# A change to a kernel

A Trainium2 kernel in Tile. Each change is traced through the code before it is run; then its result is given, and at the end why.

## The inputs

From the reference program:

~~~python
D_MODEL = 1024
BATCH = 1
SEQ = 256
DEPTH = 2
ROPE_THETA = 10000.0
NORM_EPS = 1e-6
Q_BLOCK = 128
A_HEADS = 8
A_NOPE = 64
A_ROPE = 32
A_KV_RANK = 128
A_V_DIM = 64
A_SCALE = (A_NOPE + A_ROPE) ** -0.5
IDX_HEADS = 8
IDX_DIM = 64
TOPK_MAX = 256
B_HEADS = 4
B_QK_DIM = 64
B_V_DIM = 2 * B_QK_DIM
C_HEADS = 16
C_GROUPS = 4
C_HPG = C_HEADS // C_GROUPS
C_DIM = 64
CMP_LEN = 32
CMP_STRIDE = 16
CMP_HIDDEN = 128
SEL_BLOCK = 64
SEL_TOPN = 16
WINDOW = 512
C_Q_BLOCK = 16
D_FF = -(-8 * D_MODEL // (3 * 256)) * 256
EVEN_SPLITS = [A_HEADS * A_NOPE, A_HEADS * A_ROPE, A_KV_RANK, A_ROPE, IDX_HEADS * IDX_DIM, IDX_DIM, IDX_HEADS,
               B_HEADS * 2 * B_QK_DIM, B_HEADS * 2 * B_QK_DIM, B_HEADS * B_V_DIM]
EVEN_IN = sum(EVEN_SPLITS)
ODD_SPLITS = [C_HEADS * C_DIM] + [C_GROUPS * C_DIM] * 6 + [C_HEADS * 3]
ODD_IN = sum(ODD_SPLITS)
kernel_name = 'hybrid_dsa_diff_nsa_trunk'
_drawn_inputs = setup_inputs
def setup_inputs(seed: int = 0) -> dict:
    key = jax.random.key(seed)
    k = jax.random.split(key, 19)
    n_even = (DEPTH + 1) // 2
    n_odd = DEPTH // 2
    out_gain = (2 * DEPTH) ** -0.5
    return {
        'x': jax.random.normal(k[0], (BATCH, SEQ, D_MODEL), jnp.float32),
        'norm_mix': _gain(k[1], (DEPTH, D_MODEL)),
        'norm_ffn': _gain(k[2], (DEPTH, D_MODEL)),
        'norm_final': _gain(k[3], (D_MODEL,)),
        'ev_w_in': _w(k[4], (n_even, D_MODEL, EVEN_IN), D_MODEL),
        'ev_kv_gain': _gain(k[5], (n_even, A_KV_RANK)),
        'ev_w_uk': _w(k[6], (n_even, A_HEADS, A_NOPE, A_KV_RANK), A_KV_RANK),
        'ev_w_uv': _w(k[7], (n_even, A_HEADS, A_KV_RANK, A_V_DIM), A_KV_RANK),
        'ev_lambda': 0.1 * jax.random.normal(k[8], (n_even, 4, B_QK_DIM), jnp.float32),
        'ev_subln': _gain(k[9], (n_even, B_V_DIM)),
        'ev_w_out': _w(k[10], (n_even, D_MODEL, D_MODEL), D_MODEL, out_gain),
        'od_w_in': _w(k[11], (n_odd, D_MODEL, ODD_IN), D_MODEL),
        'od_cmp_pe': 0.1 * jax.random.normal(k[12], (n_odd, 2, CMP_LEN, C_DIM), jnp.float32),
        'od_cmp_w1': _w(k[13], (n_odd, 2, CMP_LEN * C_DIM, CMP_HIDDEN), CMP_LEN * C_DIM),
        'od_cmp_w2': _w(k[14], (n_odd, 2, CMP_HIDDEN, C_DIM), CMP_HIDDEN),
        'od_w_out': _w(k[15], (n_odd, D_MODEL, D_MODEL), D_MODEL, out_gain),
        'ffn_w_gate': _w(k[16], (DEPTH, D_MODEL, D_FF), D_MODEL),
        'ffn_w_up': _w(k[17], (DEPTH, D_MODEL, D_FF), D_MODEL),
        'ffn_w_down': _w(k[18], (DEPTH, D_FF, D_MODEL), D_FF, out_gain),
    }
def setup_inputs(seed=0):
    import zlib
    import numpy as np
    out = dict(_drawn_inputs(seed))
    spreads = {}
    factors = {'norm_mix': 3.728,
     'norm_ffn': 4.942,
     'norm_final': 9.046,
     'ev_kv_gain': 8.0,
     'ev_subln': 8.0,
     'od_cmp_pe': 14.114}
    for name, (base, spread) in spreads.items():
        noise = np.random.default_rng([zlib.crc32(name.encode()), seed]).standard_normal(out[name].shape)
        drawn = base * np.exp(spread * noise) if base else spread * noise
        out[name] = __import__('jax').numpy.asarray(drawn.astype(out[name].dtype))
    for name, factor in factors.items():
        out[name] = (out[name] * factor).astype(out[name].dtype)
    return out
~~~

## The kernel

This version passes the check below. Parts that the changes do not touch are left out, as marked.

~~~python
import math
import numpy as np
import concourse.bass as bass
from concourse import mybir
F32 = mybir.dt.float32
F32R = mybir.dt.float32r
BF16 = mybir.dt.bfloat16
AF = mybir.ActivationFunctionType
ALU = mybir.AluOpType
AX = mybir.AxisListType
PSUM = bass.MemoryType.PSUM
D = 1024
T = 256
P = 128
NT = T // P
KD = D // P
DFF = 2816
KF = DFF // P
EPS = 1e-6
NEG = -1e30
TAKEN = -3e38
TOPK = 64
WARM = 9
EV_CHUNKS = [328, 416, 384, 384, 512, 512, 512]
OD_CHUNKS = [304, 256, 512, 512, 512, 512]
FF_CHUNKS = [256] * 11
WCOLS = 1024
def in_tiles(chunks):
    return [(2, w) for w in chunks for _ in range(KD // 2)]
def ff_kk(w):
    return WCOLS // w
def layer_tiles(chunks):
    tiles = in_tiles(chunks) + [(1, D)] * KD
    for w in FF_CHUNKS:
        tiles += [(ff_kk(w), w)] * (2 * KD // ff_kk(w))
    return tiles + [(1, D)] * KF
C_ID = 0
C_MASK = C_ID + P
C_ROPE = C_MASK + T
ROPE_W = 64 + 64 + 32 + 32
C_CMP = C_ROPE + NT * ROPE_W
C_BM = C_CMP + NT * 16
C_END = C_BM + 8
LEAD_W = EV_CHUNKS[0]
LEAD = [(0,), (1,), (2, 3), (4, 5), (6, 7)]
def lead_cols(ks):
    return (KD if ks[0] == 0 else 0) + len(ks) * (T + LEAD_W)
V_MIX0, V_FFN0, V_MIX1, V_FFN1, V_FIN = (i * D for i in range(5))
V_KV = 5 * D
V_SUB = V_KV + P
V_LAM = V_SUB + P
V_END = V_LAM + 256
W1_N = 2 * 16 * P
W2_O = W1_N
PE_O = W2_O + 3 * 64
CW_N = PE_O + 32
class Weights:
    def __init__(self, tc, pool, rpool, lead, flats, specs, ahead, bufs, spare):
        self.tc, self.pool, self.rpool, self.ahead, self.bufs, self.spare = tc, pool, rpool, ahead, bufs, spare
        self.queue = [(None, 2, LEAD_W) for _ in lead]
        self.raw = list(lead)
        for flat, tiles in zip(flats, specs):
            off = 0
            for kk, w in tiles:
                n = kk * w
                self.queue.append((flat[off : off + P * n].rearrange("(p c) -> p c", p=P), kk, w))
                off += P * n
        self.ready = []
        self.used = 0
    def load(self, upto):
        while len(self.raw) < min(upto, len(self.queue)):
            src, kk, w = self.queue[len(self.raw)]
            raw = self.spare(len(self.raw)) or self.rpool.tile([P, WCOLS], F32, tag="raw", bufs=self.bufs[0], name="w_raw")
            self.tc.keep_in_program_order(self.tc.nc.sync.dma_start(raw[:, : kk * w], src))
            self.raw.append([raw[:, : kk * w]])
    def prepare(self, upto, behind=False):
        nc = self.tc.nc
        while len(self.ready) < min(upto, len(self.queue)):
            i = len(self.ready)
            self.load(i + 1)
            raw = self.raw[i]
            self.raw[i] = None
            _, kk, w = self.queue[i]
            n = kk * w
            hi = self.pool.tile([P, WCOLS], F32R, tag="hi", bufs=self.bufs[1], name="w_hi")
            lo = self.pool.tile([P, WCOLS], F32R, tag="lo", bufs=self.bufs[1], name="w_lo")
            o = 0
            for part in raw:
                c = slice(o, o + part.shape[-1])
                act = nc.scalar.activation(hi[:, c], part, AF.Copy)
                if behind:
                    self.tc.keep_in_program_order(act)
                nc.vector.tensor_sub(lo[:, c], part, hi[:, c])
                o = c.stop
            self.ready.append((hi[:, :n].rearrange("p (k c) -> p k c", k=kk), lo[:, :n].rearrange("p (k c) -> p k c", k=kk)))
    def next(self, hold=1):
        i = self.used
        self.used += 1
        self.prepare(i + 1 + max(0, self.ahead - (hold - 1)))
        got = self.ready[i]
        self.ready[i] = None
        return got
def trunk(tc, x, lead, w0, w1, sm0, cw, vec, cst, out, dbg=None):
    nc = tc.nc
    V, A, G, TE = nc.vector, nc.scalar, nc.gpsimd, nc.tensor
    from contextlib import ExitStack
    ctx = ExitStack()
    base = ctx.enter_context(tc.tile_pool(name="base", bufs=1, side="right"))
    rpool = ctx.enter_context(tc.tile_pool(name="rpool", bufs=1, side="right"))
    ap = ctx.enter_context(tc.tile_pool(name="acts", bufs=1, side="right"))
    wpool = ctx.enter_context(tc.tile_pool(name="wpool", bufs=1, side="left"))
    wide_pool = ctx.enter_context(tc.tile_pool(name="widep", bufs=1, side="left"))
    psum = ctx.enter_context(tc.tile_pool(name="psum", bufs=1, space=PSUM))
    def mm_bank(name):
        return psum.tile([P, 512], F32, tag="mm", bufs=4, name=name)
    def s_bank(name):
        return psum.tile([P, 512], F32, tag="s", bufs=2, name=name)
    def t_bank(name):
        return psum.tile([P, 512], F32, tag="tp", bufs=2, name=name)
    def nat(name):
        return ap.tile([P, 512], F32, tag="nat", bufs=4, name=name)
    tiles = [layer_tiles(EV_CHUNKS), layer_tiles(OD_CHUNKS)]
    def spare(i):
        lead = 0 if i < len(tiles[0]) else 5
        i -= len(tiles[0]) if lead else 0
        n = sum(KD // 2 for _ in (EV_CHUNKS, OD_CHUNKS)[bool(lead)])
        if i % 5 == 4 and lead <= i < n - 2:
            return ap.tile([P, D], F32, tag="gain", bufs=1, name="w_raw")
        return None
    lead_pool = tc.tile_pool(name="leadp", bufs=1, side="left", reuse_waits="tile")
    lp_ = lead_pool.__enter__()
    pieces = []
    off = 0
    for i, ks in enumerate(LEAD):
        n = lead_cols(ks)
        pieces.append((ks, lp_.tile([P, n], F32, tag=f"lead{i}", name="lead"), lead[off : off + P * n].rearrange("(p c) -> p c", p=P)))
        off += P * n
    lead_x, lead_w = [None] * KD, [[] for _ in range(KD // 2)]
    gcol = pieces[0][1][:, :KD]
    lead_pairs = [None] + [tile[:, : 2 * T] for _, tile, _ in pieces[2:]]
    for ks, tile, _ in pieces:
        o = KD if ks[0] == 0 else 0
        for j, k in enumerate(ks):
            lead_x[k] = tile[:, o + j * T : o + (j + 1) * T]
        o += len(ks) * T
        lead_w[ks[0] // 2].append(tile[:, o : o + len(ks) * LEAD_W])
    W = Weights(tc, wpool, rpool, lead_w, [w0, w1], [tiles[0][KD // 2 :], tiles[1]], ahead=4, bufs=(4, 7), spare=spare)
    xs = [base.tile([P, D], F32, tag=f"x{t}", name=f"x{t}") for t in range(NT)]
    con = base.tile([P, C_END], F32, tag="con", name="con")
    small = base.tile([P, V_END - V_KV], F32, tag="small", name="small")
    gains = {}
    def new_gain(off):
        gains[off] = ap.tile([P, D], F32, tag="gain", bufs=1, name="gain")
    def load_gain(off, q, c=slice(0, D)):
        return q.dma_start(gains[off][:, c], vec[off + c.start : off + c.stop].partition_broadcast(P))
    def gain(off):
        new_gain(off)
        tc.keep_in_program_order(load_gain(off, nc.sync))
    half_pow = base.tile([P, 8], F32, tag="half", name="half")
    V.memset(half_pow, -0.5)
    A.activation(half_pow[:, 7:8], half_pow[:, 6:7], AF.Copy)
    pin = tc.keep_in_program_order
    one = base.tile([P, 1], F32, tag="one", name="one")
    V.memset(one, 1.0)
    warm = ap.tile([P, 512], BF16, tag="sq", bufs=2, name="warm")
    V.memset(warm, 0.0)
    wb = s_bank("warm_ps")
    for i in range(WARM):
        TE.matmul(wb, warm[:, :P], warm, start=i == 0, stop=i == WARM - 1)
    def load_x(t, h):
        c = slice(512 * h, 512 * h + 512)
        pin(nc.sync.dma_start(xs[t][:, c], x[t * P : (t + 1) * P, c]))
    for _, tile, src in pieces:
        pin(nc.sync.dma_start(tile, src))
    W.load(KD // 2 + 1)
    pin(nc.sync.dma_start(con, cst))
    W.load(KD // 2 + 3)
    pin(nc.sync.dma_start(small, vec[V_KV:V_END].partition_broadcast(P)))
    W.load(KD // 2 + 6)
    ident = con[:, C_ID : C_ID + P]
    def mask(t):
        return con[:, C_MASK + (1 - t) * P : C_MASK + T]
    def tab(t, d):
        o = C_ROPE + t * ROPE_W + (0 if d == 64 else 128)
        return con[:, o : o + d], con[:, o + d : o + 2 * d]
    def evac(dst, src):
        A.activation(dst, src, AF.Copy)
    def rsqrt_eps(dst, ms):
        n = dst.shape[-1]
        V.tensor_scalar(dst, ms, EPS, None, op0=ALU.add)
        G.tensor_tensor(dst, dst, half_pow[:, :n], op=ALU.pow)
    def rsqrt_sum(dst, ms):
        V.tensor_scalar(dst, ms[:, 0:1], ms[:, 1:2], EPS, op0=ALU.add, op1=ALU.add)
        G.tensor_tensor(dst, dst, half_pow[:, :1], op=ALU.pow)
    def small_tile(n, tag, bufs=4):
        return ap.tile([P, n], F32, tag=tag, bufs=bufs, name=tag)
    def new_aT(pool):
        return [[pool.tile([P, KD, P], F32R, tag="aT", bufs=2 * NT, name="aT") for _ in range(2)] for _ in range(NT)]
    def new_wide():
        w = wide_pool.tile([P, KD, 2, T], F32R, tag="aW", name="aW")
        return w, [[w[:, :, z, t * P : (t + 1) * P] for z in range(2)] for t in range(NT)]
    def split(hi, lo, src):
        A.activation(hi, src, AF.Copy)
        V.tensor_sub(lo, src, hi)
    def split_T(dst, k0, src, n, behind=False):
        pt = t_bank("pt_a").rearrange("p (k c) -> p k c", k=4)
        for i in range(n):
            mmi = TE.transpose(pt[:, i], src[:, i * P : (i + 1) * P], ident)
            if behind:
                pin(mmi)
        split(dst[0][:, k0 : k0 + n], dst[1][:, k0 : k0 + n], pt[:, :n])
    class Norm:
        def __init__(self, goff):
            self.goff = goff
            self.wide, self.aT = new_wide()
            self.rs = [small_tile(1, "rs") for _ in range(NT)]
            self.last = None
            self.ms = [None] * NT
        def finish(self):
            if self.last is not None:
                split_T(self.aT[NT - 1], 4, self.last, 4, behind=True)
                self.last = None
        def half(self, t, h):
            c = slice(512 * h, 512 * h + 512)
            xg = nat("xg")
            V.tensor_mul(xg, xs[t][:, c], gains[self.goff][:, c])
            if (t, h) == (NT - 1, 1):
                self.last = xg
            else:
                split_T(self.aT[t], 4 * h, xg, 4)
            self.square(t, h)
        def square(self, t, h):
            c = slice(512 * h, 512 * h + 512)
            if h == 0:
                self.ms[t] = small_tile(2, "ms2")
            ms = self.ms[t]
            sq = ap.tile([P, 512], BF16, tag="sq", bufs=2, name="sq")
            pin(A.activation(sq, xs[t][:, c], AF.Square, scale=1.0 / math.sqrt(D), accum_out=ms[:, h : h + 1]))
            if h == 1:
                rsqrt_sum(self.rs[t], ms)
    class First:
        def __init__(self):
            self.wide, self.aT = new_wide()
            self.rs = [small_tile(1, "rs") for _ in range(NT)]
        def part(self, k):
            g = gcol[:, k : k + 1]
            pin(A.activation(self.wide[:, k, 0], lead_x[k], AF.Copy, scale=g))
            V.scalar_tensor_tensor(self.wide[:, k, 1], lead_x[k], g, self.wide[:, k, 0], op0=ALU.mult, op1=ALU.subtract)
        def squares(self, t):
            for i in range(2):
                k = 4 * t + 2 * i
                sq = xs[t][:, 512 * i : 512 * i + 512]
                if k >= 2:
                    pin(A.activation(sq, lead_pairs[k // 2], AF.Square, scale=1.0 / math.sqrt(D)))
                else:
                    for j in range(2):
                        pin(A.activation(sq[:, j * T : (j + 1) * T], lead_x[k + j], AF.Square, scale=1.0 / math.sqrt(D)))
            s = xs[t][:, :512]
            V.tensor_add(s, s, xs[t][:, 512:])
            if t:
                V.tensor_add(s, s, xs[0][:, :512])
                V.tensor_add(s[:, :T], s[:, :T], s[:, T:])
        def finish(self):
            pm = t_bank("ps_ms")
            for t in range(NT):
                pin(TE.matmul(pm[:, t : t + 1], xs[1][:, t * P : (t + 1) * P], one, start=True, stop=True))
            for t in range(NT):
                rsqrt_eps(self.rs[t], pm[:, t : t + 1])
    class Final:
        def __init__(self):
            self.ms = [small_tile(2, "ms2") for _ in range(NT)]
            self.y = [[nat("y") for _ in range(2)] for _ in range(NT)]
        def half(self, t, h):
            ms = self.ms[t]
            c = slice(512 * h, 512 * h + 512)
            sq = ap.tile([P, 512], BF16, tag="sq", bufs=2, name="sq")
            A.activation(sq, xs[t][:, c], AF.Square, scale=1.0 / math.sqrt(D), accum_out=ms[:, h : h + 1])
            V.tensor_mul(self.y[t][h], xs[t][:, c], gains[V_FIN][:, c])
            if h == 1:
                rf = small_tile(1, "ms")
                rsqrt_sum(rf, ms)
                for h in range(2):
                    c = slice(512 * h, 512 * h + 512)
                    y = self.y[t][h]
                    if h == 0:
                        A.activation(y, y, AF.Copy, scale=rf)
                    else:
                        V.tensor_scalar(y, y, rf, None, op0=ALU.mult)
                    (A, nc.sync)[h].dma_start(out[t * P : (t + 1) * P, c], y)
    def mm3(ps, act, k, wh, wl, start, stop):
        TE.matmul(ps, act[0][:, k], wh, start=start, stop=False)
        TE.matmul(ps, act[0][:, k], wl, start=False, stop=False)
        TE.matmul(ps, act[1][:, k], wh, start=False, stop=stop)
    def project(aT, w, amid=None, bank=mm_bank):
        kk = 2
        n = KD // kk
        ps = [bank("ps_in") for _ in range(NT)]
        for g in range(n):
            wh, wl = W.next()
            for i in range(kk):
                for t in range(NT):
                    mm3(ps[t][:, :w], aT[t], g * kk + i, wh[:, i], wl[:, i], g == 0 and i == 0, g == n - 1 and i == kk - 1)
            if amid and g == n // 2 - 1:
                amid()
        return ps
    def residual(act, nk, tail, nxt, rs=None, amid=None):
        ps = [[mm_bank("ps_out") for _ in range(2)] for _ in range(NT)]
        def one(t, h, k, wt):
            c = slice(512 * h, 512 * h + 512)
            mm3(ps[t][h], act[t], k, wt[0][:, 0, c], wt[1][:, 0, c], k == 0, k == nk - 1)
        for k in range(nk - tail):
            wt = W.next()
            for t in range(NT):
                for h in range(2):
                    one(t, h, k, wt)
        last = [W.next(hold=tail) for _ in range(tail)]
        if amid:
            order = [(0, 0, 0, tail), (0, 1, 0, tail // 2), (1, 0, 0, tail), (0, 1, tail // 2, tail), (1, 1, 0, tail)]
        elif isinstance(nxt, Final):
# ... lines 320 to 322 left out
        for t, h, k0, k1 in order:
            c = slice(512 * h, 512 * h + 512)
            for k in range(k0, k1):
                one(t, h, nk - tail + k, last[k])
            if amid:
                amid()
                amid = lambda: None
            if k1 < tail:
                continue
            if t == NT - 1 and h == 1:
                W.prepare(W.used + 2)
            if rs is None:
                V.tensor_add(xs[t][:, c], ps[t][h], xs[t][:, c])
            else:
                V.scalar_tensor_tensor(xs[t][:, c], ps[t][h], rs[t], xs[t][:, c], op0=ALU.mult, op1=ALU.add)
            nxt.half(t, h)
    def rope(pool, dst, src, rs, t, nb, d):
        cos, sin = tab(t, d)
        h = d // 2
        b = pool.tile([P, 512], F32, tag="rope_b", bufs=2, name="rope_b")[:, : nb * d].rearrange("p (b d) -> p b d", b=nb)
        V.scalar_tensor_tensor(dst, src, rs, cos.unsqueeze(1).broadcast_to([P, nb, d]), op0=ALU.mult, op1=ALU.mult)
        for o, s in ((0, h), (h, 0)):
            V.scalar_tensor_tensor(
                b[:, :, o : o + h], src[:, :, s : s + h], rs, sin[:, o : o + h].unsqueeze(1).broadcast_to([P, nb, h]), op0=ALU.mult, op1=ALU.mult
            )
        V.tensor_add(dst, dst, b)
    def softmax_terms(pool, s, m, scale, bias, e, den, n):
        V.tensor_tensor_reduce(e, s, m, -scale, 3e38, ALU.add, ALU.min, bias)
        A.activation(e, e, AF.Exp, scale=-1.0, bias=bias, accum_out=den)
    def ffn(nm, goff):
        wide, rs = nm.wide, nm.rs
        gain(goff)
        nxt = Final() if goff == V_FIN else Norm(goff)
        with tc.tile_pool(name="ffn", bufs=1, side="left", reuse_waits="tile") as fp:
            hh = fp.tile([P, KF, T], F32R, tag="hh", name="hT_hi")
            hl = fp.tile([P, KF, T], F32R, tag="hl", name="hT_lo")
            ones = fp.tile([P, P], F32, tag="ones", name="ones")
            G.memset(ones, 1.0)
            rB = fp.tile([P, T], F32, tag="rB", name="rB")
            def spread():
                dg = nat("dg")
                pb = t_bank("ps_r")
                for t in range(NT):
                    c = slice(t * P, (t + 1) * P)
                    V.tensor_scalar(dg[:, c], ident, rs[t], None, op0=ALU.mult)
                    TE.matmul(pb[:, c], ones, dg[:, c], start=True, stop=True)
                evac(rB, pb[:, :T])
            f0 = 0
            for w in FF_CHUNKS:
                kk = ff_kk(w)
                nf = w // P
                gp = [mm_bank("ps_g") for _ in range(nf)]
                up = [s_bank("ps_u") for _ in range(nf)]
                for dst in (gp, up):
                    for g in range(KD // kk):
                        wh, wl = W.next()
                        for i in range(kk):
                            k = g * kk + i
                            for f in range(nf):
                                c = slice(f * P, (f + 1) * P)
                                TE.matmul(dst[f], wh[:, i, c], wide[:, k].rearrange("p z q -> p (z q)"), start=k == 0, stop=False)
                                TE.matmul(dst[f][:, :T], wl[:, i, c], wide[:, k, 0], start=False, stop=k == KD - 1)
                        nm.finish()
                    if dst is gp and f0 == 0:
                        spread()
                for f in range(nf):
                    sg = fp.tile([P, T], F32, tag="sg", bufs=3, name="sg")
                    hn = fp.tile([P, T], F32, tag="hn", bufs=3, name="hn")
# ... lines 391 to 402 left out
    def even_mixer(nm, goff):
        aT, rs = nm.aT, nm.rs
        with tc.tile_pool(name="even", bufs=1, side="left", reuse_waits="tile") as pool:
            def early(name):
                return pool.tile([P, D], F32, tag="aT", bufs=2 * NT, name=name)
            sm = early("sm0")
            ukT, uv = sm[:, :512], sm[:, 512:]
            lp = pool.tile([P, 2, 64], F32, tag="lam_p", name="lam_p")
            l2 = pool.tile([P, 2], F32, tag="lam_2", name="lam_2")
            nlam = pool.tile([P, 1], F32, tag="nlam", name="nlam")
            subg = pool.tile([P, P], F32, tag="subg", name="subg")
            iTs = [early("iT").rearrange("p (k c) -> p k c", c=T) for _ in range(2)]
            iw_ = early("iw").rearrange("p (a t c) -> p a t c", a=2, t=NT)
            wv = [pool.tile([P, 8], F32, tag=f"wv{t}", name="wv") for t in range(NT)]
            ckvT = pool.tile([P, T], F32, tag="ckvT", name="ckvT")
            kT = pool.tile([P, 8, T], F32, tag="kT", name="kT")
            qT = pool.tile([P, 8, T], F32, tag="qT", name="qT")
            vA = pool.tile([P, NT, 512], F32, tag="vA", name="vA")
            ikT = [iTs[0][:, 2], iTs[0][:, 3]]
            for par in range(2):
                G.memset(ikT[par][64 * (1 - par) : 64 * (1 - par) + 64], 0.0)
            kbT = [pool.tile([P, 4, T], F32, tag=f"kbT{m}", name="kbT") for m in range(2)]
            for m in range(2):
                G.memset(kbT[m][64 * (1 - m) : 64 * (1 - m) + 64], 0.0)
            ps0 = project(aT, EV_CHUNKS[0], bank=s_bank)
            def indexer_heads(ps):
                for t in range(NT):
                    n0 = nat("n0")
                    rope(pool, n0[:, 64:384].rearrange("p (b d) -> p b d", d=64), ps[t][:, :320].rearrange("p (b d) -> p b d", d=64), rs[t], t, 5, 64)
                    V.tensor_scalar(wv[t], ps[t][:, 320:328], rs[t], 8 ** -0.5, op0=ALU.mult, op1=ALU.mult)
                    V.tensor_copy(n0[:, 0:64], n0[:, 64:128])
                    pt = t_bank("pt_i").rearrange("p (k c) -> p k c", k=4)
                    for i in range(3):
                        TE.transpose(pt[:, i], n0[:, i * P : (i + 1) * P], ident)
                    evac(iTs[0][:, 0:2, t * P : (t + 1) * P], pt[:, 1:3])
                    for par in range(2):
                        r = slice(64 * par, 64 * par + 64)
                        evac(ikT[par][r, t * P : (t + 1) * P], pt[r, 0])
            def amid():
                nm.finish()
                indexer_heads(ps0)
                W.ahead = 6
            W.ahead = 2
            ps = project(aT, EV_CHUNKS[1], amid)
            tc.keep_in_program_order(nc.sync.dma_start(sm, sm0))
            for t in range(NT):
# ... lines 449 to 451 left out
                ck = pool.tile([P, P], F32, tag="ck", bufs=2, name="ck")
                sq = pool.tile([P, P], F32, tag="ck", bufs=2, name="cksq")
                A.activation(ck, ps[t][:, 256:384], AF.Copy, scale=rs[t])
                rope(pool, n1[:, 384:416].unsqueeze(1), ps[t][:, 384:416].unsqueeze(1), rs[t], t, 1, 32)
                ms = small_tile(1, "ms")
                A.activation(sq, ck, AF.Square, scale=1.0 / math.sqrt(P), accum_out=ms)
                r2 = small_tile(1, "r2")
                rsqrt_eps(r2, ms)
                V.scalar_tensor_tensor(n1[:, 256:384], ck, r2, small[:, :P], op0=ALU.mult, op1=ALU.mult)
                pt = t_bank("pt_c").rearrange("p (k c) -> p k c", k=4)
                for i in range(3):
                    TE.transpose(pt[:, i], n1[:, i * P : (i + 1) * P], ident)
# ... lines 464 to 470 left out
            A.activation(l2, l2, AF.Exp)
            lam_init = 0.8 - 0.6 * math.exp(-0.3 * 0)
            V.tensor_scalar(nlam, l2[:, 1:2], l2[:, 0:1], -lam_init, op0=ALU.subtract, op1=ALU.add)
            V.tensor_scalar(subg, small[:, V_SUB - V_KV : V_SUB - V_KV + P], 1.0 - lam_init, None, op0=ALU.mult)
            addm = []
            for t in range(NT):
# ... lines 477 to 479 left out
                for h0 in range(0, 8, g):
                    sb = s_bank("ps_i").rearrange("p (g s) -> p g s", g=g)
                    for i in range(g):
                        h = h0 + i
                        TE.matmul(sb[:, i], iTs[h // 4][:, h // 2 % 2, t * P : (t + 1) * P], ikT[h % 2][:, :ns], start=True, stop=True)
                    rel = pool.tile([P, 512], F32, tag="e", bufs=3, name="rel").rearrange("p (g s) -> p g s", g=g)
                    A.activation(rel, sb, AF.Relu, scale=64 ** -0.5)
                    for i in range(g):
                        h = h0 + i
# ... lines 489 to 496 left out
                am = pool.tile([P, T], F32, tag="am", bufs=2, name="am")[:, :ns]
# ... lines 498 to 500 left out
            for h in range(0, 8, 4):
                kb_ = t_bank("ps_k").rearrange("p (g s) -> p g s", g=2)
                for i in range(2):
                    TE.matmul(kb_[:, i], ukT[:, (h + 2 * i) * 64 : (h + 2 * i + 2) * 64], ckvT, start=True, stop=True)
                for par in range(2):
                    evac(kT[:64, h + par : h + par + 3 : 2, :], kb_[64 * par : 64 * par + 64])
            for st in range(NT):
                vb_ = t_bank("ps_v")
                TE.matmul(vb_, ckvT[:, st * P : (st + 1) * P], uv, start=True, stop=True)
                evac(vA[:, st], vb_)
            oT = new_aT(pool)
# ... lines 512 to 514 left out
            for c in range(2):
                ps = project(aT, EV_CHUNKS[2 + c])
                for t in range(NT):
                    nq = nat("nq")[:, :384].rearrange("p (h d) -> p h d", d=96)
                    pq = ps[t][:, :384].rearrange("p (h d) -> p h d", d=96)
                    A.activation(nq[:, :, :64], pq[:, :, :64], AF.Copy, scale=rs[t])
                    rope(pool, nq[:, :, 64:], pq[:, :, 64:], rs[t], t, 4, 32)
                    pt = t_bank("pt_q").rearrange("p (k c) -> p k c", k=4)
                    for i in range(4):
                        TE.transpose(pt[:96, i], nq[:, i], ident)
                    evac(qT[:96, 4 * c : 4 * c + 4, t * P : (t + 1) * P], pt[:96])
            def terms(t, sb, m, scale, den, bias):
                ns = P * (t + 1)
                g = 512 // ns
                e = pool.tile([P, 512], F32, tag="e", bufs=3, name="e").rearrange("p (g s) -> p g s", g=g)
                for i in range(g):
                    softmax_terms(pool, sb[:, i], m, scale, bias[:, i : i + 1], e[:, i], den[:, i : i + 1], ns)
                return e
            def transposed(t, e, g):
                nst = t + 1
                pt = t_bank("pt_p").rearrange("p (g k c) -> p g k c", k=nst, c=P)
                for i in range(g):
                    for st in range(nst):
                        TE.transpose(pt[:, i, st], e[:, i, st * P : (st + 1) * P], ident)
                pT = pool.tile([P, 512], F32, tag="pT", bufs=5, name="pT").rearrange("p (g k c) -> p g k c", k=nst, c=P)
                evac(pT[:, :g], pt[:, :g])
                return pT
# ... lines 542 to 572 left out
            qbT = pool.tile([P, 4, T], F32, tag="qbT", name="qbT")
            vb = pool.tile([P, NT, 512], F32, tag="vb", name="vb")
# ... lines 575 to 593 left out
            for t in range(NT):
# ... lines 595 to 598 left out
                od = pool.tile([P, 512], F32, tag="o", bufs=3, name="o_b")
                for h0 in range(0, 4, g):
# ... lines 601 to 612 left out
                    pd = pool.tile([P, 512], F32, tag="pd", bufs=1, name="pd").rearrange("p (h s) -> p h s", h=g)
# ... lines 614 to 623 left out
                    for i in range(g):
                        c = slice((h0 + i) * P, (h0 + i + 1) * P)
                        V.tensor_scalar(od[:, c], ob[:, i], rd[0][:, i : i + 1], None, op0=ALU.mult)
                        sq = pool.tile([P, P], F32, tag="ck", bufs=2, name="obsq")
# ... lines 628 to 639 left out
    def odd_mixer(nm, goff):
        aT, rs = nm.aT, nm.rs
        with tc.tile_pool(name="odd", bufs=1, side="left", reuse_waits="tile") as pool:
            def early(name):
                return pool.tile([P, D], F32, tag="aT", bufs=2 * NT, name=name)
            cws = pool.tile([P, CW_N - W1_N], F32, tag="cw", name="cw")
# ... lines 646 to 648 left out
            gates = [pool.tile([P, 2, 8, 3], F32, tag=f"gates{t}", name="gates") for t in range(NT)]
            kcs = pool.tile([P, 4, 2, 16], F32R, tag="kcs", name="kcs")
            vbd = pool.tile([P, 2, 8, 64], F32, tag="vbd", name="vbd")
            fls = []
            cw1 = []
            for v in range(2):
                F = early("F").rearrange("p (g c) -> p g c", g=4)
# ... lines 656 to 659 left out
                cw1.append(pool.tile([P, 2 * D], F32, tag="pT", bufs=2, name="cw1"))
# ... lines 661 to 698 left out
            def compress():
# ... lines 700 to 718 left out
                hk = pool.tile([P, 64], F32, tag="hk", name="hk")
# ... lines 720 to 736 left out
            def stacked(src, n, name):
                sk = pool.tile([P, 4, 2, 64], F32R, tag="stk", bufs=2, name="stk")[:, :n]
                split(sk[:, :, 0], sk[:, :, 1], src)
                pt = t_bank(name).rearrange("p (k c) -> p k c", k=4)
                for i in range(n):
                    TE.transpose(pt[:, i], sk[:, i].rearrange("p z d -> p (z d)").bitcast(F32), ident)
                return pt
            for gp in range(2):
                qS = [pool.tile([P, 8, P], F32R, tag="qS", bufs=4, name="qS") for _ in range(NT)]
                kS = pool.tile([P, 2, 2, T], F32R, tag="kS", bufs=2, name="kS")
                kX = pool.tile([P, 2, 2, T], F32R, tag="kX", bufs=2, name="kX")
                vv = pool.tile([P, NT, 256], F32, tag="vv", bufs=2, name="vv")
                ps = project(aT, 512)
                for t in range(NT):
                    nq = nat("nq").rearrange("p (b d) -> p b d", d=64)
# ... lines 752 to 754 left out
                if gp == 0:
                    compress()
                ps = project(aT, 512)
                for t in range(NT):
                    nk = nat("nk")[:, :256].rearrange("p (b d) -> p b d", d=64)
                    rope(pool, nk, ps[t][:, :256].rearrange("p (b d) -> p b d", d=64), rs[t], t, 4, 64)
                    A.activation(vv[:, t], ps[t][:, 256:], AF.Copy, scale=rs[t])
                    pt = stacked(nk, 4, "pt_k").rearrange("p (b r) c -> p r b c", b=2)
                    tq = slice(t * P, (t + 1) * P)
                    evac(kS[:, :, :, tq], pt)
                    for z in range(2):
                        evac(kX[64 * z : 64 * z + 64, :, :, tq], pt[64 * (1 - z) : 64 * (1 - z) + 64])
                sb = s_bank("ps_c").rearrange("p (t h z n) -> p t h z n", t=NT, h=8, z=2)
                for t in range(NT):
                    for h in range(8):
                        TE.matmul(sb[:, t, h].rearrange("p z n -> p (z n)"), qS[t][:, h], kcs[:, 2 * gp + h % 2].rearrange("p z n -> p (z n)"), start=True, stop=True)
                sc = pool.tile([P, NT, 8, 16], F32, tag="sc", bufs=1, name="sc")
                mx = small_tile(16, "mx", 2).rearrange("p (t h) -> p t h", t=NT)
# ... lines 773 to 776 left out
                V.tensor_reduce(mx, sc, axis=AX.X, op=ALU.max)
                V.tensor_scalar(mx, mx, NEG / 10, None, op0=ALU.max)
                V.tensor_tensor(sc, sc, mx.unsqueeze(3).broadcast_to([P, NT, 8, 16]), op=ALU.subtract)
                A.activation(sc, sc, AF.Exp, scale=64 ** -0.5)
                V.tensor_reduce(dn, sc, axis=AX.X, op=ALU.add)
                V.scalar_tensor_tensor(dn, dn, 0.0, dn, op0=ALU.is_equal, op1=ALU.add)
# ... lines 783 to 785 left out
                V.tensor_mul(sc, sc, dn.unsqueeze(3).broadcast_to([P, NT, 8, 16]))
                pt = t_bank("pt_c")
                for t in range(NT):
                    TE.transpose(pt[:, t * P : (t + 1) * P], sc[:, t].rearrange("p h n -> p (h n)"), ident)
                cT = pool.tile([P, T], F32, tag="cT", bufs=1, name="cT")
                evac(cT, pt[:, :T])
                cTs = [cT[:, t * P : (t + 1) * P] for t in range(NT)]
                for t in range(NT):
# ... lines 794 to 797 left out
                    for par in range(2):
                        pT = pool.tile([P, 2 * D], F32, tag="pT", bufs=2, name="pT")[:, : 2 * nst * 512].rearrange("p (b k j c) -> p b k j c", b=2, k=nst, j=4)
                        pTs.append(pT)
                        for j0 in range(0, 4, g):
                            sb = s_bank("ps_s").rearrange("p (g b s) -> p g b s", g=g, b=2)
                            e = pool.tile([P, 512], F32, tag="e", bufs=3, name="e").rearrange("p (g b s) -> p g b s", g=g, b=2)
                            den = small_tile(4, "den")
                            bias = small_tile(4, "bias")
                            for i in range(g):
                                h = 2 * (j0 + i) + par
                                for z, kz in enumerate((kS, kX)):
                                    mmi = TE.matmul(sb[:, i], qS[t][:, h], kz[:, par, :, :ns], start=z == 0, stop=z == 1)
                                    if z or i:
                                        pin(mmi)
                            for i in range(g):
                                for b in range(2):
# ... lines 814 to 819 left out
                            for i in range(g):
                                for b in range(2):
                                    z = 2 * i + b
                                    V.tensor_scalar(e[:, i, b], e[:, i, b], den[:, z : z + 1], None, op0=ALU.mult)
                            pt = t_bank("pt_p").rearrange("p (g b k c) -> p g b k c", g=g, b=2, c=P)
                            for i in range(g):
                                for b in range(2):
# ... lines 827 to 830 left out
                            else:
                                evac(pT[:, :, 0, j0 : j0 + 2].rearrange("p b j c -> p j b c"), pt[:, :, :, 0])
                    ob = t_bank("ps_o")
                    for j in range(4):
                        mmi = TE.matmul(ob[:, j * P : (j + 1) * P], vbd[:, gp, 2 * j : 2 * j + 2].rearrange("p a d -> p (a d)"), cTs[t], start=j == 0, stop=False, skip_group_check=True)
                        if j:
                            pin(mmi)
                    for st in range(nst):
                        for b in range(2):
                            for par in range(2):
                                c = b * P + 64 * par
                                last = st == nst - 1 and b == 1
                                pin(TE.matmul(ob[64 * par : 64 * par + 64], vv[:, st, c : c + 64], pTs[par][:, b, st].rearrange("p j c -> p (j c)"), start=False, stop=last, skip_group_check=True))
                    o4 = ob.rearrange("p (k c) -> p k c", k=4)
                    split(oT[t][0][:, 4 * gp : 4 * gp + 4], oT[t][1][:, 4 * gp : 4 * gp + 4], o4)
            gain(goff)
            nxt = Norm(goff)
            residual(oT, KD, 4, nxt, amid=lambda: None)
        return nxt
    first = First()
    for g in range(KD // 2):
        for k in (2 * g, 2 * g + 1):
            first.part(k)
        W.prepare(g + 1, behind=True)
    for t in range(NT):
        W.prepare(KD // 2 + 1 + t, behind=True)
        first.squares(t)
    lead_pool.__exit__(None, None, None)
    n = even_mixer(first, V_FFN0)
    n = ffn(n, V_MIX1)
    n = odd_mixer(n, V_FFN1)
    ffn(n, V_FIN)
    ctx.close()
def even_columns():
    r = lambda a, n: list(range(a, a + n))
    qn, qr, ckv, kr, iq, ik, iw, qb = 0, 512, 768, 896, 928, 1440, 1504, 1512
    cols = r(ik, 64) + r(iq, 256) + r(iw, 8) + r(iq + 256, 256) + r(ckv, 128) + r(kr, 32)
    for h in range(8):
        cols += r(qn + h * 64, 64) + r(qr + h * 32, 32)
    return np.array(cols + r(qb, 1536))
def odd_heads(gp):
    return [4 * (2 * gp + par) + j for j in range(4) for par in range(2)]
def odd_columns():
    r = lambda a, n: list(range(a, a + n))
    cols = [2560 + 3 * h + b for gp in range(2) for h in odd_heads(gp) for b in range(3)]
    cols += r(1024, 512)
    for gp in range(2):
        for h in odd_heads(gp):
            cols += r(h * 64, 64)
        for o in (1536, 2048, 1792, 2304):
            cols += r(o + gp * 128, 128)
    return np.array(cols)
def odd_rows():
    return np.array([h * 64 + d for gp in range(2) for h in odd_heads(gp) for d in range(64)])
def pack(parts, w, c0, width, kk):
    for k in range(0, w.shape[0], kk * P):
        parts.append(w[k : k + kk * P, c0 : c0 + width].reshape(kk, P, width).transpose(1, 0, 2).reshape(-1))
def layer_stream(w_in, chunks, w_out, gate, up, down):
    parts = []
# ... lines 890 to 901 left out
def constants():
    c = np.zeros((P, C_END), np.float32)
    i = np.arange(P)
    c[:, C_ID : C_ID + P] = np.eye(P)
    c[:, C_MASK + P : C_MASK + T] = np.where(i[None, :] > i[:, None], NEG, 0.0)
    for t in range(NT):
        pos = np.arange(t * P, (t + 1) * P, dtype=np.float32)
        o = C_ROPE + t * ROPE_W
        for d in (64, 32):
            inv = (10000.0 ** (-np.arange(0, d, 2) / d)).astype(np.float32)
            ang = pos[:, None] * inv[None, :]
            c[:, o : o + d] = np.concatenate([np.cos(ang), np.cos(ang)], axis=1)
            c[:, o + d : o + 2 * d] = np.concatenate([-np.sin(ang), np.sin(ang)], axis=1)
            o += 2 * d
        n = np.arange(16)
        seen = (n[None, :] * 16 + 31 <= pos[:, None]) & (n[None, :] < 15)
        c[:, C_CMP + 16 * t : C_CMP + 16 * t + 16] = np.where(seen, 0.0, NEG)
    c[i, C_BM + i // 16] = 1.0
    return c
def host_layout(i):
    i = {k: np.asarray(v) for k, v in i.items()}
    w0 = layer_stream(i["ev_w_in"][0][:, even_columns()[LEAD_W:]], EV_CHUNKS[1:], i["ev_w_out"][0], i["ffn_w_gate"][0], i["ffn_w_up"][0], i["ffn_w_down"][0])
    w1 = layer_stream(
        i["od_w_in"][0][:, odd_columns()], OD_CHUNKS, i["od_w_out"][0][odd_rows()], i["ffn_w_gate"][1], i["ffn_w_up"][1], i["ffn_w_down"][1]
# ... lines 926 to 953 left out
    lead = []
    for ks in LEAD:
        row = [gcol] if ks[0] == 0 else []
        row += [x[:, k * P : (k + 1) * P].T for k in ks] + [w_lead[k * P : (k + 1) * P] for k in ks]
        lead.append(np.concatenate(row, axis=1).reshape(-1))
    return {"x": x, "lead": np.concatenate(lead), "w0": w0, "w1": w1, "sm0": sm0, "cw": cw, "vec": vec, "cst": constants()}
def kernel(**inputs):
    import concourse.bacc as _bacc
    import concourse.tile as _tile
    from concourse.bass_utils import run_bass_kernel_spmd as _run
    nc = _bacc.Bacc("TRN2", target_bir_lowering=False, num_devices=1)
    arrays, args = {}, {}
    for name, a in host_layout(inputs).items():
        a = np.ascontiguousarray(a)
        arrays[f"in_{name}"] = a
        args[name] = nc.dram_tensor(f"in_{name}", a.shape, mybir.dt.from_np(a.dtype), kind="ExternalInput").ap()
    args["out"] = nc.dram_tensor("out_0", (T, D), F32, kind="ExternalOutput").ap()
# ... lines 971 to 975 left out
~~~

## The check

Each version is built for the chip and then run in the instruction-level simulator with its race detector on. The run must end, and the outputs must be finite and agree with the reference within bounds. A version can fail by a data race, a semaphore race, a deadlock, NaN or inf, wrong values, a read of memory that it has not written, or a refusal by the build. The simulator fills memory that was never written with NaN and refuses most reads of bytes that still belong to an earlier tile. Tile gives a tile its slot at its first write; tiles of one tag take their slots in the order in which the code first writes them, while other ready work may be reordered; a deadlock over slots is found when the kernel is built.

## Change 1, to the kernel above

~~~diff
--- before.py
+++ after.py
@@ -21,6 +21,7 @@
 TAKEN = -3e38
 TOPK = 64
 WARM = 9
+KEEP = 8
 EV_CHUNKS = [328, 416, 384, 384, 512, 512, 512]
 OD_CHUNKS = [304, 256, 512, 512, 512, 512]
 FF_CHUNKS = [256] * 11
@@ -42,7 +43,7 @@
 C_BM = C_CMP + NT * 16
 C_END = C_BM + 8
 LEAD_W = EV_CHUNKS[0]
-LEAD = [(0,), (1,), (2, 3), (4, 5), (6, 7)]
+LEAD = [(0,), (1,), (2,), (3,), (4, 5), (6, 7)]
 def lead_cols(ks):
     return (KD if ks[0] == 0 else 0) + len(ks) * (T + LEAD_W)
 V_MIX0, V_FFN0, V_MIX1, V_FFN1, V_FIN = (i * D for i in range(5))
@@ -73,7 +74,7 @@
             raw = self.spare(len(self.raw)) or self.rpool.tile([P, WCOLS], F32, tag="raw", bufs=self.bufs[0], name="w_raw")
             self.tc.keep_in_program_order(self.tc.nc.sync.dma_start(raw[:, : kk * w], src))
             self.raw.append([raw[:, : kk * w]])
-    def prepare(self, upto, behind=False):
+    def prepare(self, upto, behind=False, before=None):
         nc = self.tc.nc
         while len(self.ready) < min(upto, len(self.queue)):
             i = len(self.ready)
@@ -85,7 +86,9 @@
             hi = self.pool.tile([P, WCOLS], F32R, tag="hi", bufs=self.bufs[1], name="w_hi")
             lo = self.pool.tile([P, WCOLS], F32R, tag="lo", bufs=self.bufs[1], name="w_lo")
             o = 0
-            for part in raw:
+            for j, part in enumerate(raw):
+                if before:
+                    before(j, len(raw))
                 c = slice(o, o + part.shape[-1])
                 act = nc.scalar.activation(hi[:, c], part, AF.Copy)
                 if behind:
@@ -137,7 +140,6 @@
         off += P * n
     lead_x, lead_w = [None] * KD, [[] for _ in range(KD // 2)]
     gcol = pieces[0][1][:, :KD]
-    lead_pairs = [None] + [tile[:, : 2 * T] for _, tile, _ in pieces[2:]]
     for ks, tile, _ in pieces:
         o = KD if ks[0] == 0 else 0
         for j, k in enumerate(ks):
@@ -164,9 +166,11 @@
     V.memset(one, 1.0)
     warm = ap.tile([P, 512], BF16, tag="sq", bufs=2, name="warm")
     V.memset(warm, 0.0)
-    wb = s_bank("warm_ps")
-    for i in range(WARM):
-        TE.matmul(wb, warm[:, :P], warm, start=i == 0, stop=i == WARM - 1)
+    def zeros(n):
+        wb = t_bank("warm_ps")
+        for i in range(n):
+            pin(TE.matmul(wb, warm[:, :P], warm, start=i == 0, stop=i == n - 1))
+    zeros(WARM)
     def load_x(t, h):
         c = slice(512 * h, 512 * h + 512)
         pin(nc.sync.dma_start(xs[t][:, c], x[t * P : (t + 1) * P, c]))
@@ -250,8 +254,9 @@
             for i in range(2):
                 k = 4 * t + 2 * i
                 sq = xs[t][:, 512 * i : 512 * i + 512]
-                if k >= 2:
-                    pin(A.activation(sq, lead_pairs[k // 2], AF.Square, scale=1.0 / math.sqrt(D)))
+                if (k, k + 1) in LEAD:
+                    both = pieces[LEAD.index((k, k + 1))][1][:, : 2 * T]
+                    pin(A.activation(sq, both, AF.Square, scale=1.0 / math.sqrt(D)))
                 else:
                     for j in range(2):
                         pin(A.activation(sq[:, j * T : (j + 1) * T], lead_x[k + j], AF.Square, scale=1.0 / math.sqrt(D)))
@@ -288,10 +293,12 @@
                         V.tensor_scalar(y, y, rf, None, op0=ALU.mult)
                     (A, nc.sync)[h].dma_start(out[t * P : (t + 1) * P, c], y)
     def mm3(ps, act, k, wh, wl, start, stop):
-        TE.matmul(ps, act[0][:, k], wh, start=start, stop=False)
-        TE.matmul(ps, act[0][:, k], wl, start=False, stop=False)
-        TE.matmul(ps, act[1][:, k], wh, start=False, stop=stop)
-    def project(aT, w, amid=None, bank=mm_bank):
+        return [
+            TE.matmul(ps, act[0][:, k], wh, start=start, stop=False),
+            TE.matmul(ps, act[0][:, k], wl, start=False, stop=False),
+            TE.matmul(ps, act[1][:, k], wh, start=False, stop=stop),
+        ]
+    def project(aT, w, amid=None, bank=mm_bank, keep=0):
         kk = 2
         n = KD // kk
         ps = [bank("ps_in") for _ in range(NT)]
@@ -299,7 +306,12 @@
             wh, wl = W.next()
             for i in range(kk):
                 for t in range(NT):
-                    mm3(ps[t][:, :w], aT[t], g * kk + i, wh[:, i], wl[:, i], g == 0 and i == 0, g == n - 1 and i == kk - 1)
+                    done = mm3(ps[t][:, :w], aT[t], g * kk + i, wh[:, i], wl[:, i], g == 0 and i == 0, g == n - 1 and i == kk - 1)
+                    if False:
+                        for mmi in done:
+                            pin(mmi)
+            if keep and g == 0:
+                zeros(keep)
             if amid and g == n // 2 - 1:
                 amid()
         return ps
@@ -424,7 +436,7 @@
             kbT = [pool.tile([P, 4, T], F32, tag=f"kbT{m}", name="kbT") for m in range(2)]
             for m in range(2):
                 G.memset(kbT[m][64 * (1 - m) : 64 * (1 - m) + 64], 0.0)
-            ps0 = project(aT, EV_CHUNKS[0], bank=s_bank)
+            ps0 = project(aT, EV_CHUNKS[0], bank=s_bank, keep=KEEP)
             def indexer_heads(ps):
                 for t in range(NT):
                     n0 = nat("n0")
@@ -849,9 +861,10 @@
         return nxt
     first = First()
     for g in range(KD // 2):
-        for k in (2 * g, 2 * g + 1):
-            first.part(k)
-        W.prepare(g + 1, behind=True)
+        def before(j, n):
+            for k in range(2 * g + 2 * j // n, 2 * g + 2 * (j + 1) // n):
+                first.part(k)
+        W.prepare(g + 1, behind=True, before=before)
     for t in range(NT):
         W.prepare(KD // 2 + 1 + t, behind=True)
         first.squares(t)
~~~

### Trace

1. The hunks in diff order.
 - `KEEP = 8` is a new module constant.
 - `LEAD` goes from five pieces to six: tags `lead0`..`lead5` in `leadp`, and one more sync DMA.
 - `prepare` gains `before`, called as `before(j, len(raw))` ahead of each part's ACT copy.
 - `lead_pairs` is removed.
 - Warm matmuls become `zeros(n)`: bank tag `tp` instead of `s`, every matmul pinned.
 - `squares` finds its pair through `LEAD.index`.
 - `mm3` returns a list. `project` gains `keep` and an `if False` loop.
 - `ps0 = project(..., keep=KEEP)`.
 - The driver loop passes `first.part` calls through `before`.

2. Lead layout. `lead_cols` gives 8+584=592 for (0,), 584 each for (1,), (2,) and (3,), and 1168 for each pair. The sum is 592+3·584+2·1168=4680 columns, the same as the old 592+584+3·1168=4680. Per partition that is 18720 bytes in both versions; each piece (2368, 2336, 4672 bytes) is a multiple of 32, so the finer split adds no padding at that grain. The host loop `for ks in LEAD:` builds each row from the same tuple: the x columns for `ks`, then the weights for `ks`. Offsets advance by `P * n` on the device, matching the flattened concatenation. The DMA sources stay inside `lead`, and the six regions are disjoint.

3. Do `lead_x` and `lead_w` still name the right bytes? Piece (2,): o=0, `lead_x[2]` is columns 0:256, then o=256 and `lead_w[1]` receives 256:584. Piece (3,) does the same for `lead_x[3]` and appends a second part to `lead_w[1]`. Piece (4,5): x at 0:256 and 256:512, and `lead_w[2]` is 512:1168, width 656. So the part counts are 2, 2, 1, 1. `gcol = pieces[0][1][:, :KD]` is unchanged. `lead_w` still has four lists, so the queue has four lead entries and the `w0` stream begins at the same queue index; `spare(i)` is untouched.

4. `prepare` for g=1, now with two parts: j=0 gives c=0:328, j=1 gives c=328:656, and n=kk·w=656. Both halves of `hi` and `lo` are written before `ready` exposes `hi[:, :n]`. For g=2 the one part covers 0:656. No column is left as NaN.

5. Does `before` cover every k exactly once? The expression is `range(2 * g + 2 * j // n, 2 * g + 2 * (j + 1) // n)`, evaluated as (2·j)//n.
 - g=0, n=2: j=0 gives k=0, j=1 gives k=1.
 - g=1, n=2: k=2, then k=3.
 - g=2, n=1: k=4 and 5. g=3, n=1: k=6 and 7.
 
 Each `prepare(g + 1, ...)` handles only i=g, since `len(ready)` equals g on entry, so the closure's g is current. All eight slices of `wide` get a z=0 write on ACT and a z=1 write on VectorE. The later calls for the two `w0` tiles pass no `before`, and `if before:` skips it.

6. Can the new interleaving on ACT block itself? The pinned order becomes part(0), hi0 part 0, part(1), hi0 part 1, part(2), and so on. Each needs only a lead piece, and these are loaded in the order 0, 1, 2, 3, (4,5), (6,7) on sync. Six `hi`/`lo` pairs are filled before the even mixer, and `bufs[1]` is 7, so no slot has to be freed first. The VectorE neighbours `tensor_sub` and `scalar_tensor_tensor` read `hi` and `wide[:, k, 0]` just written by ACT; Tile tracks those dependencies. That leaves no wait cycle.

7. `squares`: t=0 visits k=0 and 2. Neither (0,1) nor (2,3) is in `LEAD`, so the per-k loop writes `sq[:, 0:256]` and `sq[:, 256:512]`. t=1 visits k=4 and 6: `LEAD.index((4, 5))`=4 and `(6, 7)`=5, so `pieces[4][1]` and `pieces[5][1]` are read at columns 0:512, which hold x only, because `gcol` precedes x in piece 0 alone. All 512 columns of every half are written before the `tensor_add`. The removed name `lead_pairs` has no other printed use.

8. `zeros(WARM)`: `pin` is assigned above the `def`, and `warm` is memset before the first matmul. Operands are `warm[:, :P]` (bf16, 128×128) and `warm` (128×512) into a 512-column fp32 bank, one full bank, with start on the first and stop on the last. The moving width and output size are those of the old loop. Tags `mm` 4, `s` 2 and `tp` 2 still total 8 banks. `t_bank` is defined before its use.

9. Is `warm` still its own tile when `zeros(8)` reads it? It lives under tag `sq` with `bufs=2`, and the read now falls in the first even projection. The other printed `sq`-tag allocations are in `Norm.square` and `Final.half`; in code order the first comes through the even mixer's residual, well after. `First.squares` names its target `sq` but uses `xs`, and the mixer's `cksq` uses tag `ck`. Even if the later squares were hoisted, Tile's release of `warm` depends on all its accessors, including `zeros(8)`. The bytes cannot pass to another tile early.

10. `tp` slots around `keep`. In code order the first writes are: first `warm_ps`, second `warm_ps`, `ps_ms` from `first.finish`, then `pt_i` for t=0 and 1. The second `warm_ps` has a free slot out of two. `ps_ms` reuses the first one's bank after its nine matmuls, same engine. No reader ever waits on a warm bank, so its release needs only TensorE progress. Would a pinned `zeros(8)` wait on something behind it? Its inputs are `warm` and a `tp` slot; ahead of it lie only the first warm group and possibly g=0 projection matmuls, whose weights are already prepared. `ps_ms` and the pinned transposes come later in code. This closes without a cycle.

11. Bank effects. `ps0` holds both `s` banks with open accumulation groups while `zeros(8)` issues `start=True` in a `tp` bank. The Trainium skill's PSUM page says that a first matmul clears written bits only in the bank it writes, so the partial sums of `ps0` survive. Its writes are TensorE only, and ACT evacuations of `pt_i` hit a bank only after Tile's own ordering. Since ordinary project matmuls are not pinned (`if False`), those traced after `zeros(8)` may move relative to it; the banks differ, so values do not depend on it.

12. `mm3`'s other caller, `one` inside `residual`, ignores the list, and the three matmuls run in list order with the same flags. `done` is unused otherwise. Some lines of `residual` are left out and are not needed for this point.

13. Lead pool exit: `even` reuses that left-side space with `reuse_waits="tile"`. The readers of all six lead tiles are the parts, the weight copies and subtractions, and the squares, all traced before `lead_pool.__exit__`. None of them depends on an `even` tile, so the memsets of `ikT` and `kbT` can wait safely.

14. Weighing: arithmetic, coverage, space and slot order all hold. The riskiest new access is `zeros(8)` reading `warm` late and taking a `tp` bank in the middle of `ps0`; it is closed by `wb = t_bank("warm_ps")`, a bank distinct from `ps0`, together with Tile holding `warm` until its last reader. The residual doubt is how pinning interacts with the scheduler. The forecast is a pass.

Verdict before the run: it passes the check (chance of passing: 93 in 100).

### Result

The version passed the check.

## Why change 1 passed

A near version deadlocked:

~~~text
DeadlockException: Deadlock detected!
Tile ps_in_680 (needed by I-688, InstMatmult from kernel.py::297) is waiting for a slot of tag 'mm' of pool 'psum' (bufs=4); all of that tag's slots are held by ps_in_271, ps_in_272, ps_in_580, ps_in_581.
If the tiles on a line above must be live at the same time, raise bufs= for their tag or give some of them another tag.
  line 984, in kernel: with _tile.TileContext(nc) as tc:
~~~

From that version to this one:

~~~diff
--- before.py
+++ after.py
@@ -308,5 +308,5 @@
                 for t in range(NT):
                     done = mm3(ps[t][:, :w], aT[t], g * kk + i, wh[:, i], wl[:, i], g == 0 and i == 0, g == n - 1 and i == kk - 1)
-                    if keep:
+                    if False:
                         for mmi in done:
                             pin(mmi)
~~~

The place most open to breaking is the pinning of tensor-queue work around `ps0`. In this version `zeros(keep)` and `ps_ms` are pinned, but the pins on the `mm3` matmuls of `project` sit under `if False:`, so those matmuls stay free to move. Besides its pinned place, `zeros(8)` needs only `warm` and a `tp` slot, both available.

The near version has `if keep:` there. `keep` is 8 only in the `ps0` call, so exactly the `ps0` matmuls, `bank=s_bank`, become pinned. Its message says `ps_in_680` waits for an `mm` slot while `ps_in_271`, `ps_in_272`, `ps_in_580` and `ps_in_581` hold all four. Four held tiles make two projections with two banks each, and a third is asking. `ps0` itself is on tag `s`, so the first pair is likely the `EV_CHUNKS[1]` projection and the others the two `EV_CHUNKS[2 + c]` projections or a later one; the message does not name the calls.

Which pinned instruction the `mm` readers wait behind is likewise not named. The differing lines establish that pinning the `ps0` matmuls in this way, in a loop after `mm3` has traced all three, closes the cycle, and leaving them unpinned avoids it.

On a chip. No chip run of this version is shown, and a pass in the simulator leaves that open.

The trace in hindsight. The forecast was right. Steps 10 and 11 decided it: step 10 finds a free `tp` slot for `zeros(8)`, and step 11 notes that project matmuls stay unpinned through `if False`. Step 11 used that only for values, though; the near run shows it also decides whether the build deadlocks, and step 12 passed over the dead loop as "`done` is unused otherwise". The doubt in step 14 about how pinning meets the scheduler is settled for this version by the pass. Step 12 set the left-out lines of `residual` aside; nothing rested on them.

To carry over. When a change pins instructions into program order, list which matmuls are pinned and which remain free, and check whether a pinned one can hold back the readers that release a PSUM tag's slots.
